# A change to a kernel

A Trainium2 kernel in raw Bass. Each change is traced through the code before it is run; then its result is given, and at the end why.

## The inputs

From the reference program:

~~~python
D_MODEL = 1024
BATCH = 1
SEQ = 256
DEPTH = 2
GRID_W = 64
CTX_LEN = 256
HEAD_DIM = 64
D_CONV = 512
CONV_K = 31
NA_HEADS = 8
NA_MAX_ROWS = 8
NA_COLS = 16
WA_HEADS = 8
WA_KV_HEADS = 2
WA_WINDOW = 128
WA_BLOCK = 128
ROPE_BASE = 10000.0
EPS = 1e-6
D_NA = NA_HEADS * HEAD_DIM
D_WA = WA_HEADS * HEAD_DIM
D_WA_KV = WA_KV_HEADS * HEAD_DIM
SPLIT_SIZES = (2 * D_CONV, D_CONV, D_NA, D_NA, D_NA, D_NA, D_WA, D_WA_KV, D_WA_KV, D_WA, 3 * D_MODEL)
D_IN = sum(SPLIT_SIZES)
SPLIT_POINTS = tuple(int(v) for v in np.cumsum(SPLIT_SIZES)[:-1])
SPLIT_STARTS = (0,) + SPLIT_POINTS
NSA_HEADS = 8
NSA_GROUPS = 2
CMP_BLOCK = 32
CMP_STRIDE = 16
CMP_HIDDEN = 256
SEL_BLOCK = 64
SEL_TOPK = 8
NSA_WINDOW = 512
SWA_HEADS = 8
SWA_GROUPS = 2
SWA_WINDOW = 128
FOX_HEADS = 8
FOX_GATE_BIAS = 3.0
Q_BLOCK = 128
REL_BUCKETS = 32
REL_MAX_DIST = 128
D_FF = 2816
N_BRANCH = 3
LN_EPS = 1e-5
DN_ALPHA = (2 * DEPTH) ** 0.25
DN_BETA = (8 * DEPTH) ** -0.25
W_A = NSA_HEADS * HEAD_DIM
def setup_inputs(seed=0):
    out = dict(first_inputs(seed))
    for name, value in second_inputs(seed + 1).items():
        if name != "x":
            out[name + "_2"] = value
    return out
def setup_inputs(seed=0):
    import zlib
    import numpy as np
    out = dict(_drawn_inputs(seed))
    spreads = {}
    factors = {'ctx': 3.548,
     'norm_g': 8.0,
     'b_ada': 5.718,
     'conv_b': 8.0,
     'cln_g': 8.0,
     'cln_b': 8.0,
     'na_q_norm': 8.0,
     'na_k_norm': 8.0,
     'na_rpb': 8.0,
     'wa_q_norm': 8.0,
     'wa_k_norm': 8.0,
     'wa_sink': 8.0,
     'cmp_pe_k_2': 8.0,
     'cmp_pe_v_2': 7.578,
     'cmp_k_w1_2': 3.358,
     'cmp_k_w2_2': 3.446,
     'swa_sinks_2': 8.0,
     'fox_b_f_2': 64.0,
     'b_gate_2': 64.0}
    for name, (base, spread) in spreads.items():
        noise = np.random.default_rng([zlib.crc32(name.encode()), seed]).standard_normal(out[name].shape)
        drawn = base * np.exp(spread * noise) if base else spread * noise
        out[name] = jnp.asarray(drawn.astype(out[name].dtype))
    for name, factor in factors.items():
        out[name] = (out[name] * factor).astype(out[name].dtype)
    return out
~~~

## The kernel

This version passes the check below. Parts that the changes do not touch are left out, as marked.

~~~python
from contextlib import ExitStack
import numpy as np
import concourse.bass as bass
from concourse import mybir
F32 = mybir.dt.float32
F32R = mybir.dt.float32r
ALU = mybir.AluOpType
ACT = mybir.ActivationFunctionType
AX = mybir.AxisListType
P = 128
D = 1024
KT = D // P
S = 256
# ... lines 14 to 22 left out
CB = 16
# ... lines 24 to 38 left out
ADA_CHUNKS = 12
ADA_FIRST = 8
# ... lines 41 to 54 left out
    at, out = 0, {}
# ... lines 56 to 67 left out
VECS, N_VEC = _columns([
# ... lines 69 to 76 left out
        self.sem, self.n = sem, 0
def build(nc, wstream, xT, ctxT, cT, consts, vecs, rpb, rel, out):
    ctx = ExitStack()
    with ctx:
        names = {}
        def sb(name, shape, dt=F32, stack=ctx, side="left"):
            names[name] = names.get(name, 0) + 1
            if names[name] > 1:
                name = f"{name}_{names[name]}"
            return stack.enter_context(nc.sbuf_tensor(name, shape, dt, side=side))
        def count(name):
            return Count(ctx.enter_context(nc.semaphore(name)))
        ring = sb("ring", [P, RING, CB * P])
        w_hi = sb("w_hi", [P, 2, CB * P], F32R)
# ... lines 91 to 98 stand in the diff
        vec = sb("vec", [P, DEPTH, N_VEC])
        psum = ctx.enter_context(nc.psum_tensor("psum", [P, 4096], F32))
        def const(name, rows=P):
            a, b = CONSTS[name]
            return cst[0:rows, a:b]
        def par(layer, name):
            a, b = VECS[name]
            return vec[:, layer, a:b]
        landed = [count("landed_even"), count("landed_odd")]
        hi_done = count("hi_done")
        split_done = count("split_done")
        chunk_done = count("chunk_done")
        acc_free = count("acc_free")
        loaded = count("loaded")
        step = count("step")
# ... lines 114 to 119 stand in the diff
        tile_done = count("tile_done")
        updated = count("updated")
        centred = count("centred")
        squared = count("squared")
        rooted = count("rooted")
        scaled_x = count("scaled_x")
        affine = count("affine")
        upper = count("upper")
        lower = count("lower")
# ... lines 129 to 144 left out
        g0 = [0]
# ... lines 146 to 152 left out
        def round_next(act, i, s):
            c = g0[0] + s + 1
            act.wait_ge(landed[c % 2].sem, 16 * (c // 2 + i + 1))
            if c > 1 or not isinstance(i, int) or i:
                act.wait_ge(chunk_done.sem, c - 1 + 2 * i)
            for half in range(2):
                round_half(act, c, i, half)
        def round_half(act, c, i, half):
            h = slice(half * HALF, (half + 1) * HALF)
            act.activation(w_hi[:, c % 2, h], ring[:, (c + 2 * i) % RING, h], ACT.Copy).then_inc(hi_done.sem, 1)
# ... lines 163 to 166 left out
        def rest_half(dve, c, i, half):
            h = slice(half * HALF, (half + 1) * HALF)
            dve.wait_ge(hi_done.sem, 2 * c + 1 + half + 4 * i)
            dve.tensor_tensor(w_lo[:, c % 2, h], ring[:, (c + 2 * i) % RING, h],
                              w_hi[:, c % 2, h].bitcast(F32), ALU.subtract).then_inc(split_done.sem, 1)
# ... lines 172 to 189 left out
        def acc(s, n, at=0):
            a = 2048 * ((g0[0] + s) % 2) + at
            return psum[:, a:a + n]
        def pe_half(pe, i, s, half):
            pe.wait_ge(split_done.sem, 2 * (g0[0] + s) + 1 + half + 4 * i)
        def pe_acc(pe, i, s):
            c = g0[0] + s
            if c > 1 or not isinstance(i, int) or i:
                pe.wait_ge(acc_free.sem, c - 1 + 2 * i)
        def three(pe, o, w_cols, c, hi, lo, first, last):
            pe.matmul(o, w_hi[:, c, w_cols], hi, start=first, stop=False)
            pe.matmul(o, w_hi[:, c, w_cols], lo, start=False, stop=False)
            return pe.matmul(o, w_lo[:, c, w_cols], hi, start=False, stop=last)
        def pe_columns(pe, i, s, hi, lo, tok, kt=KT, before=None, out=None, half_read=None):
            if out is None:
                pe_acc(pe, i, s)
                out = acc(s, CB // kt * tok)
            c = (g0[0] + s) % 2
            for m in range(CB // kt):
                for k in range(kt):
                    n = m * kt + k
                    if n % (CB // 2) == 0:
                        pe_half(pe, i, s, 2 * n // CB)
                    if before and m == 0:
                        before(k)
                    mm = three(pe, out[:, m * tok:m * tok + tok], slice(n * P, n * P + P), c, hi(k), lo(k), k == 0,
# ... lines 216 to 221 stand in the diff
            pe_half(pe, 0, 0, 1)
            for k in range(KT):
                before(k)
                for m in range(2):
                    mm = three(pe, acc(0, tok, m * 512), slice((m * KT + k) * P, (m * KT + k + 1) * P), g0[0] % 2,
                               hi(k), lo(k), k == 0, k == KT - 1)
            mm.then_inc(chunk_done.sem, 1)
        def pe_rows(pe, i, s, tok, cols):
            pe_acc(pe, i, s)
            c = (g0[0] + s) % 2
            for t in range(tok // P):
                for k in range(KT):
                    if t == 0 and k % (KT // 2) == 0:
                        pe_half(pe, i, s, 2 * k // KT)
                    o = acc(s, cols, t * 256)
                    w = slice(k * 256, k * 256 + cols)
                    hi, lo = x_hi[:, k, t * P:t * P + P], x_lo[:, k, t * P:t * P + P]
                    pe.matmul(o, hi, w_hi[:, c, w], start=k == 0, stop=False)
                    pe.matmul(o, lo, w_hi[:, c, w], start=False, stop=False)
                    mm = pe.matmul(o, hi, w_lo[:, c, w], start=False, stop=k == KT - 1)
            mm.then_inc(chunk_done.sem, 1)
        def pe_stacked(pe, i, s, o, both, first, last):
            c = (g0[0] + s) % 2
            for k in range(KT):
                if k % (KT // 2) == 0:
                    pe_half(pe, i, s, 2 * k // KT)
# ... lines 248 to 250 left out
            mm.then_inc(chunk_done.sem, 1)
# ... lines 252 to 255 left out
        def start_stage(c_in):
            with nc.Block() as block:
# ... lines 258 to 264 left out
                def _(act):
                    act.dma_start(c_in[:], cT).then_inc(loaded.sem, 16)
                    act.wait_ge(landed[0].sem, 16)
                    for half in range(2):
                        h = slice(half * HALF, (half + 1) * HALF)
                        act.activation(w_hi[:, 0, h], ring[:, 0, h], ACT.Copy).then_inc(hi_done.sem, 1)
                    act.wait_ge(loaded.sem, 16)
                    act.activation(c_in[:], c_in[:], ACT.Silu).then_inc(step.sem, 1)
# ... lines 273 to 290 left out
        def modulation(dve, o, b_ada, at, turned_to, m0):
# ... lines 292 to 296 left out
            dve.wait_ge(modulated.sem, m0 + 1)
            dve.tensor_tensor(o, v[:, :, 2:4], o, ALU.add).then_inc(modulated.sem, 1)
# ... lines 299 to 303 left out
        def mod_stage(mod, rows, tables):
            r0, lb, t0, m0 = rooted.n, loaded.n, rows_turned.n, modulated.n
            with nc.Block() as block:
                @block.sync
                def _(sp):
                    sp.wait_ge(read.sem, read.n + 2)
# ... lines 310 to 312 left out
                def _(pe):
                    turn_rows(pe, rows, 2 * KT, 0)
                    pe.matmul(psum[0:2 * HEADS, 2048:2048 + 511], tables[0][:], tables[1][:], start=True, stop=True
                              ).then_inc(read.sem, 1)
                @block.scalar
                def _(act):
                    inverse_root(act, psum[:, 1024:1024 + 2 * S], rs[:], eps_col, r0)
                    act.wait_ge(read.sem, read.n + 1)
                    act.activation(tables[2][:], psum[0:2 * HEADS, 2048:2048 + 511], ACT.Copy).then_inc(read.sem, 1)
# ... lines 322 to 334 left out
        def ada_stage(rows, scratch, tables):
# ... lines 336 to 339 left out
            with nc.Block() as block:
# ... lines 341 to 373 left out
                def _(act):
                    act.preload_act_table_set("natural_log")
                    for j in range(n):
                        i, s = j // 2, j % 2
                        round_next(act, i, s)
                        act.wait_ge(chunk_done.sem, g0[0] + s + 1 + 2 * i)
# ... lines 380 to 396 left out
        def inverse_root(act, mean_square, rs, eps, done):
            act.activation(rs, mean_square, ACT.Ln, bias=eps).then_inc(rooted.sem, 1)
            act.wait_ge(rooted.sem, done + 1)
# ... lines 400 to 403 left out
        def model_norm(mod, scales, scratch):
            m0, u0, l0, s0 = mixed.n, upper.n, lower.n, scaled_x.n
            def act_steps(act):
                for k in range(KT):
# ... lines 408 to 411 left out
                    o.then_inc(mixed.sem, 1)
                round_next(act, 0, 0)
            def pool_steps(pool):
                for k in range(KT):
                    pool.wait_ge(mixed.sem, m0 + k + 1)
                    pool.tensor_copy(x_hi[:, k, :], scratch(k)).then_inc(upper.sem, 1)
            def dve_steps(dve):
                for n in range(KT + 3):
# ... lines 420 to 422 left out
                    if k >= 0:
                        dve.wait_ge(upper.sem, u0 + k + 1)
                        dve.tensor_tensor(x_lo[:, k, :], scratch(k), x_hi[:, k, :].bitcast(F32), ALU.subtract
                                          ).then_inc(lower.sem, 1)
# ... lines 427 to 429 left out
            n = Norm(None, act_steps, dve_steps, lambda pe, k: pe.wait_ge(lower.sem, l0 + k + 1))
            n.pool = pool_steps
            return n
        class Moments:
# ... lines 434 to 452 left out
            def act(self, act, c):
                act.preload_act_table_set("natural_log")
                if self.more:
                    act.wait_ge(landed[c % 2].sem, 16 * (c // 2 + 1))
                    act.wait_ge(chunk_done.sem, c - 1)
# ... lines 458 to 471 left out
        def layer_norm(layer, which):
            gains, biases = par(layer, f"ln{which}_g"), par(layer, f"ln{which}_b")
            r0, s0, u0, l0 = rooted.n, scaled_x.n, upper.n, lower.n
# ... lines 475 to 477 left out
            def act_steps(act):
# ... lines 479 to 482 left out
                for k in range(KT):
                    act.wait_ge(lower.sem, l0 + k + 1)
                    act.activation(src(k), src(k), ACT.Identity, bias=biases[:, k:k + 1]).then_inc(affine.sem, 1)
            def dve_steps(dve):
                dve.wait_ge(rooted.sem, r0)
                for n in range(KT + 2):
# ... lines 489 to 492 left out
                    if 0 <= k < KT:
                        dve.wait_ge(upper.sem, u0 + k + 1)
                        dve.scalar_tensor_tensor(out=x_lo[:, k, 0:S], in0=src(k), scalar=biases[:, k:k + 1],
                                                 in1=x_hi[:, k, 0:S].bitcast(F32), op0=ALU.add, op1=ALU.subtract
                                                 ).then_inc(lower.sem, 1)
# ... lines 498 to 500 left out
            return Norm(None, act_steps, dve_steps, lambda pe, k: pe.wait_ge(lower.sem, l0 + k + 1))
# ... lines 502 to 514 left out
        class Attention:
# ... lines 516 to 589 left out
            def dve(self, dve, t):
# ... lines 591 to 625 left out
                if 0 <= v < self.U:
                    n, gate = self.steps[v]["n"], self.steps[v].get("gate")
# ... lines 628 to 634 left out
                if v in self.ends and self.halves:
                    pair = self.steps[v]["pair"]
                    hi, lo = self.dst(pair)
# ... lines 638 to 645 left out
            def act_turned(self, act, t):
                v = t - self.LAG_T
                if 0 <= v < self.U:
# ... lines 649 to 654 left out
                    act.activation(self.probT[0:w, v % self.TURNS, :, 0:n],
                                   psum[0:w, at:at + wide].rearrange("p (h k) -> p h k", h=2)[:, :, 0:n],
                                   ACT.Copy).then_inc(turned_sb.sem, 1)
            def act_exp(self, act, t):
# ... lines 659 to 672 left out
                if self.halves and v in self.ends:
                    pair = self.steps[v]["pair"]
                    hi, _lo = self.dst(pair)
                    act.wait_ge(summed.sem, self.at(summed, v))
                    act.activation(hi, self.out(pair)[:, 0:hi.shape[1]], ACT.Copy).then_inc(taken_hi.sem, 1)
        def attention_buffers(st, keys, turned_at=None, side="left"):
# ... lines 679 to 681 left out
        def merge_stage(layer, branches, y, sg, prod, op_hi, op_lo, tok, take_out, halves):
# ... lines 683 to 691 left out
            if later:
                first, gates = 2, ADA_CHUNKS - ADA_FIRST
# ... lines 694 to 705 left out
            u0, l0, m0, a0, w0 = upper.n, lower.n, mixed.n, added.n, gpart.n
# ... lines 707 to 754 left out
            with nc.Block() as block:
# ... lines 756 to 892 left out
                def _(dve):
                    def y_lower(part, m):
                        dve.wait_ge(upper.sem, u0 + 3 * per_branch + part + 1)
                        dve.tensor_tensor(x_lo[:, m, 0:tok], y[:, m, 0:tok], x_hi[:, m, 0:tok].bitcast(F32),
                                          ALU.subtract).then_inc(lower.sem, 1)
                    inner = 0
                    for j, (kind, b, i) in enumerate(seq):
# ... lines 900 to 918 left out
                        if kind == "gate":
# ... lines 920 to 923 left out
                            dve.tensor_tensor(branches[b][:, m, 0:tok], branches[b][:, m, 0:tok], prod[:, m, 0:tok],
                                              ALU.mult).then_inc(mixed.sem, 1)
                        if (kind, i) == ("merge", 0):
                            for h in range(2):
                                m = slice(2 * h, 2 * h + 2)
                                dve.wait_ge(upper.sem, u0 + per_branch * b + h + 1)
                                dve.tensor_tensor(op_lo[:, m, 0:tok], branches[b][:, m, 0:tok],
                                                  op_hi[:, m, 0:tok].bitcast(F32), ALU.subtract
                                                  ).then_inc(lower.sem, 1)
                        if kind == "proj":
# ... lines 934 to 936 left out
                            dve.wait_ge(chunk_done.sem, g0[0] + j + 1)
                            if b:
                                dve.wait_ge(mixed.sem, m0 + 2 * b + 2)
# ... lines 940 to 948 left out
                            for piece in range(2 if b else 0):
# ... lines 950 to 955 left out
                                dve.tensor_tensor(dest, dest, prod[:, m, 0:tok], ALU.add).then_inc(added.sem, 1)
# ... lines 957 to 1008 left out
        def block1(layer):
            tok = 2 * S if layer == 0 else S
            sets = tok // S
            with ExitStack() as st:
# ... lines 1013 to 1040 left out
                with ExitStack() as st2:
# ... lines 1042 to 1047 left out
                    def take_out(dve, j, i, out):
                        dve.wait_ge(chunk_done.sem, g0[0] + j + 1)
# ... lines 1050 to 1062 left out
        def glu_stage(layer, cpad, glu_gate, tok, norm, na_bias):
# ... lines 1064 to 1068 left out
            with nc.Block() as block:
# ... lines 1070 to 1080 left out
                def _(pe):
                    hi, lo = model_operand(tok)
# ... lines 1083 to 1099 left out
                def _(act):
                    norm.act(act)
                    for j in range(n):
                        if j:
                            round_next(act, j // 2, j % 2)
                        act.wait_ge(chunk_done.sem, g0[0] + j + 1)
# ... lines 1106 to 1122 left out
                def _(dve):
                    norm.dve(dve)
                    for j in range(n):
                        if j:
                            rest_next(dve, j // 2, j % 2)
                        if j >= 2:
                            m = slice(2 * j - 4, 2 * j - 2)
                            dve.wait_ge(acc_free.sem, g0[0] + j + 1)
                            for w in range(sets):
                                v = cpad[:, m, w, PAD:PAD + S]
                                dve.tensor_tensor(v, v, glu_gate[:, m, w * S:w * S + S], ALU.mult
                                                  ).then_inc(read.sem, 1)
# ... lines 1135 to 1174 left out
        def qkv_stage(layer, tok, conv, nq, nk, nv, wq, wk, wv, tmp, st):
# ... lines 1176 to 1195 left out
            with nc.Block() as block:
# ... lines 1197 to 1228 left out
                def _(act):
                    for j, (gain, t, o) in enumerate(plan):
                        round_next(act, j // 2, j % 2)
                        act.wait_ge(chunk_done.sem, g0[0] + j + 1)
                        if gain is None:
                            a = acc(j % 2, 1024).rearrange("p (t c) -> p t c", t=4)[:, :, 0:o.shape[2]]
                            act.activation(o, a, ACT.Copy).then_inc(acc_free.sem, 1)
                        else:
                            a = acc(j % 2, 2 * t).rearrange("p (m t) -> p m t", m=2)
                            act.wait_ge(read.sem, d0 + 4)
# ... lines 1239 to 1250 left out
                def _(dve):
                    first = VECS["na_q"][0]
                    for a in (0, 2):
                        dve.tensor_scalar(gains[:, a:a + 1], vec[:, layer, first + a:first + a + 1], DH ** -0.5,
                                          None, ALU.mult).then_inc(read.sem, 1)
                        dve.tensor_copy(gains[:, a + 1:a + 2], vec[:, layer, first + a + 1:first + a + 2]
                                        ).then_inc(read.sem, 1)
# ... lines 1258 to 1269 left out
                def _(pool):
                    def norm(e):
# ... lines 1272 to 1280 left out
                    def finish(e):
# ... lines 1282 to 1285 left out
                        pool.tensor_tensor(q, q, sines[:], ALU.add).then_inc(finished.sem, 1)
# ... lines 1287 to 1309 left out
        def steps_of(tok, q, k, group, vals, bias, sink, pair0):
            steps = []
            for pair in range(4):
                for tile in range(tok // P):
                    h = (2 * pair, 2 * pair + 1)
                    first = 0 if tile < 2 else S
# ... lines 1316 to 1324 left out
        def attend_both(layer, tok, conv, nq, nk, nv, na_bias, wq, wk, wv):
            with ExitStack() as st:
# ... lines 1327 to 1332 left out
                a = Attention(near + window, lambda pair: (nq, wq)[pair // 4][:, pair % 4, 0:tok],
                              attention_buffers(st, 2 * S))
                with nc.Block() as block:
# ... lines 1336 to 1340 left out
                    def _(dve):
                        cuts = [len(conv.order) - conv.LATER + round(conv.LATER * t / a.U) for t in range(a.U + 1)]
# ... lines 1343 to 1346 left out
                    @block.scalar
                    def _(act):
                        for t in range(a.length):
                            a.act_turned(act, t)
                            a.act_exp(act, t)
        for layer in range(DEPTH):
            block1(layer)
# ... lines 1354 to 1360 stand in the diff
                parted.n += 2
# ... lines 1362 to 1368 stand in the diff
                    sp.dma_start(rel_bias[:, h:h + HEADS, :], bass.AP(
# ... lines 1370 to 1383 stand in the diff
                if part:
                    dve.wait_ge(mixed.sem, self.m0 + 4)
                    m = const("cmp_mask").rearrange("p (t c) -> p t c", t=2).unsqueeze(1).to_broadcast(
                        [P, HEADS, 2, NC_CMP])
                    dve.tensor_tensor(cmp_bias[:, :, 1, :], rel_bias[:, 0:HEADS, 31:256:16], m[:, :, 1, :], ALU.add)
                    dve.tensor_tensor(cmp_bias[:, :, 0, 0:7], rel_bias[:, 0:HEADS, 159:256:16], m[:, :, 0, 0:7],
                                      ALU.add)
                    dve.tensor_copy(cmp_bias[:, :, 0, 7:], m[:, :, 0, 7:]).then_inc(step.sem, 1)
        def ffn_stage(layer, norm, more=True, bias=None):
            lead = 2 if bias else 1
            at = S if bias else 0
            up, down = FFN_UP_CHUNKS, FFN_DOWN_CHUNKS
            order = [(m + (5 if (g0[0] + up - 1) % 2 else 1)) % KT for m in range(KT)]
            moments = Moments(order, 512 * order[0] + S, more)
            d0, v0 = tile_done.n, updated.n
# ... lines 1399 to 1408 stand in the diff
                def pairs_of(eng, chunk, between=None):
                    for i in range(lead):
                        chunk(i, 0)
                        chunk(i, 1)
                        if between:
                            between(eng, i)
                    with eng.Fori(lead, up // 2) as i:
                        chunk(i, 0)
                        chunk(i, 1)
                with nc.Block() as block:
                    @block.sync
                    def _(sp):
                        if bias:
                            bias.sync(sp)
# ... lines 1423 to 1434 stand in the diff
                            pe_half(pe, up // 2 + i, s, 1)
                            pe.wait_ge(lower.sem, l0 + 2 * s + 2 + 4 * i)
                            for m in order:
                                o = psum[:, 512 * m:512 * m + S]
                                for k in range(2):
                                    kt = 4 * i + 2 * s + k
                                    b = (k * KT + m) * P
                                    mm = three(pe, o, slice(b, b + P), c, h_hi[:, kt, :], h_lo[:, kt, :], False, k == 1)
                                mm.then_inc((chunk_done if m == order[-1] else tile_done).sem, 1)
                        def chunk(i, s, start):
                            c = (g0[0] + s) % 2
                            for k in range(2):
                                pe_half(pe, up // 2 + i, s, k)
                                kt = 4 * i + 2 * s + k
                                pe.wait_ge(lower.sem, l0 + 2 * s + k + 1 + 4 * i)
                                for m in order:
                                    if start and k == 0 and m == order[-2]:
                                        pe.wait_ge(acc_free.sem, g0[0] + up)
                                    b = (k * KT + m) * P
                                    o = psum[:, 512 * m:512 * m + S]
                                    pe.matmul(o, w_hi[:, c, b:b + P], h_hi[:, kt, :], start=start and k == 0,
                                              stop=False)
                                    pe.matmul(o, w_hi[:, c, b:b + P], h_lo[:, kt, :], start=False, stop=False)
                                    mm = pe.matmul(o, w_lo[:, c, b:b + P], h_hi[:, kt, :], start=False, stop=False)
                            mm.then_inc(chunk_done.sem, 1)
                        pe.wait_ge(acc_free.sem, g0[0] + up - 1)
# ... lines 1461 to 1467 left out
                    @block.scalar
                    def _(act):
                        if norm:
                            norm.act(act)
                        def chunk(i, s):
                            if not (norm and first(i, s)):
# ... lines 1474 to 1480 stand in the diff
                            round_next(act, i, 1)
                        round_next(act, (up + down) // 2, 0)
                        moments.act(act, g0[0] + up + down + 1)
                    @block.vector
                    def _(dve):
                        if norm:
                            norm.dve(dve)
# ... lines 1488 to 1497 stand in the diff
                        with dve.Fori(up // 2, (up + down) // 2) as i:
                            rest_next(dve, i, 0)
                            rest_next(dve, i, 1)
                        rest_next(dve, (up + down) // 2, 0)
                        dve.wait_ge(affine.sem, x0)
                        for n, m in enumerate(order):
                            if n < KT - 1:
                                dve.wait_ge(tile_done.sem, d0 + n + 1)
                            else:
                                dve.wait_ge(chunk_done.sem, g0[0] + up + down)
                            o = dve.scalar_tensor_tensor(out=x[:, m, 0:S], in0=x[:, m, 0:S], scalar=DN_ALPHA,
                                                         in1=psum[:, 512 * m:512 * m + S], op0=ALU.mult, op1=ALU.add)
# ... lines 1510 to 1513 left out
                        moments.dve(dve, g0[0] + up + down + 1)
                    @block.gpsimd
                    def _(pool):
                        def chunk(i, s):
                            j = 2 * i + s
                            pool.wait_ge(acc_free.sem, g0[0] + s + 1 + 2 * i)
                            pool.tensor_copy(h_hi[:, j, :], hid[:, s, :]).then_inc(upper.sem, 1)
                            pool.wait_ge(upper.sem, h0 + s + 1 + 2 * i)
                            pool.tensor_tensor(h_lo[:, j, :], hid[:, s, :], h_hi[:, j, :].bitcast(F32),
# ... lines 1523 to 1528 stand in the diff
            updated.n += KT - 1
            used(up + down)
        def mix_stage(layer):
            with ExitStack() as st:
                kv_cmp, prod = x[:, 0:4, S:], x[:, 0:4, S:]
                v_c = x[:, 4:8, S:]
                kkf = (x_hi[:, 0:4, S:], x_lo[:, 0:4, S:])
                qb = (x_hi[:, 4:8, S:], x_lo[:, 4:8, S:])
                qa = [sb("qa", [P, 4, S], F32R, stack=st) for _ in range(2)]
                v_b = sb("v_b", [P, 2, 160], stack=st, side="right")
# ... lines 1539 to 1542 left out
                with ExitStack() as st2:
# ... lines 1544 to 1553 left out
                    qc = [sb("qc", [P, 4, S], F32R, stack=st, side="right") for _ in range(2)]
# ... lines 1555 to 1573 left out
        def woven(steps, halves, extra=()):
            out, done = [], 0
# ... lines 1576 to 1582 left out
        def pe_half_columns(pe, j, half, hi, lo, kt, place, middle, before=None):
# ... lines 1584 to 1595 left out
        def pe_half_rows(pe, j, t, cols, middle):
# ... lines 1597 to 1601 left out
            for k in range(KT):
# ... lines 1603 to 1605 left out
                hi, lo = x_hi[:, k, t * P:t * P + P], x_lo[:, k, t * P:t * P + P]
# ... lines 1607 to 1641 left out
        def round_ahead(act, j, half):
            c = g0[0] + j + 1
            if half == 0:
                act.wait_ge(landed[c % 2].sem, 16 * (c // 2 + 1))
                act.wait_ge(chunk_done.sem, c - 1)
            round_half(act, c, 0, half)
        def attend_and_project(a, forget, plan):
# ... lines 1649 to 1654 left out
            with nc.Block() as block:
# ... lines 1656 to 1659 left out
                def _(pe):
                    hi, lo = model_operand(S)
                    split = SplitSteps(pe, a)
                    for what, j, half in items:
# ... lines 1664 to 1667 left out
                        else:
# ... lines 1669 to 1673 left out
                            if half:
                                mm.then_inc(chunk_done.sem, 1)
                @block.scalar
                def _(act):
                    def take(j):
                        kind, o, scale = plan[j]
                        act.wait_ge(chunk_done.sem, g0[0] + j + 1)
                        act.wait_ge(acc_free.sem, g0[0] + j)
                        if kind == "r":
                            act.activation(o, result(j)[:, :, 0:o.shape[2]], ACT.Copy).then_inc(acc_free.sem, 1)
                        else:
                            act.activation(o[0], result(j), ACT.Copy, scale=scale).then_inc(upper.sem, 1)
# ... lines 1686 to 1712 left out
        def attend_and_merge(a, branches, y, sg, prod, bias, moments):
# ... lines 1714 to 1720 left out
            u0, l0, a0, p0 = upper.n, lower.n, added.n, parted.n
# ... lines 1722 to 1731 left out
            with nc.Block() as block:
# ... lines 1733 to 1736 left out
                def _(pe):
                    hi, lo = model_operand(S)
                    split = SplitSteps(pe, a)
                    for what, j, half in items:
# ... lines 1741 to 1752 left out
                        elif kind == "out":
                            def y_made(k):
                                if k in (0, 4, 6) and i == 0:
                                    pe.wait_ge(lower.sem, l0 + (0, 4, 6).index(k) + 1)
# ... lines 1757 to 1760 left out
                        if half:
                            mm.then_inc(chunk_done.sem, 1)
# ... lines 1763 to 1766 left out
                def _(act):
                    def y_upper(m):
                        act.activation(x_hi[:, m, 0:S], y[:, m, :], ACT.Copy, scale=0.5).then_inc(upper.sem, 1)
                    def take(j):
                        kind, b, i = seq[j]
                        if kind == "merge":
                            act.wait_ge(chunk_done.sem, g0[0] + j + 1)
# ... lines 1774 to 1784 left out
                    def half_chunk(j, half):
# ... lines 1786 to 1788 left out
                        if (j, half) == (last_proj, 1):
                            act.wait_ge(chunk_done.sem, g0[0] + j)
# ... lines 1791 to 1795 left out
                def _(dve):
                    def y_lower(part, m):
                        dve.wait_ge(upper.sem, u0 + part + 1)
                        dve.scalar_tensor_tensor(out=x_lo[:, m, 0:S], in0=y[:, m, :], scalar=0.5,
                                                 in1=x_hi[:, m, 0:S].bitcast(F32), op0=ALU.mult, op1=ALU.subtract
                                                 ).then_inc(lower.sem, 1)
                    def take(j):
                        kind, b, i = seq[j]
                        if kind == "out":
                            xs = x[:, 2 * i:2 * i + 2, 0:S]
                            dve.wait_ge(chunk_done.sem, g0[0] + j + 1)
                            dve.scalar_tensor_tensor(out=xs, in0=xs, scalar=DN_ALPHA,
                                                     in1=acc(j, 2 * S).rearrange("p (m t) -> p m t", m=2),
                                                     op0=ALU.mult, op1=ALU.add).then_inc(acc_free.sem, 1)
# ... lines 1810 to 1812 left out
                        dve.wait_ge(chunk_done.sem, g0[0] + j + 1)
# ... lines 1814 to 1822 left out
                        for piece in range(2 if b else 0):
# ... lines 1824 to 1829 left out
                            dve.tensor_tensor(dest, dest, prod[:, m, :], ALU.add).then_inc(added.sem, 1)
# ... lines 1831 to 1845 left out
                    for m in range(2):
                        xs = x[:, KT - 2 + m, 0:S]
                        dve.wait_ge(*((tile_done.sem, tile_done.n + 1), (chunk_done.sem, g0[0] + n))[m])
                        dve.scalar_tensor_tensor(out=xs, in0=xs, scalar=DN_ALPHA, in1=acc(n - 1, S, 512 * m),
                                                 op0=ALU.mult, op1=ALU.add).then_inc((updated, acc_free)[m].sem, 1)
# ... lines 1851 to 1859 left out
        def project_and_compress(layer, plan, norm, kkc, vc, v_b, gates, st):
            flat = sb("flat", [P, 4, CMP_T // 2, NC_CMP], stack=st)
            sb("half_line", [P, HALF_LINE], stack=st)
            both = sb("both", [P, 2, CMP_T // 2, P], F32R, stack=st)
# ... lines 1864 to 1877 left out
            with nc.Block() as block:
                @block.sync
                def _(sp):
                    def double(t, done):
                        sp.dma_start(t[high, 0:4:2], t[low, 0:4:2]).then_inc(done.sem, 16)
                        sp.dma_start(t[low, 1:4:2], t[high, 1:4:2]).then_inc(done.sem, 16)
# ... lines 1884 to 1931 left out
                def _(act):
                    norm.act(act)
                    for j, (kind, o, scale) in enumerate(plan):
                        if j:
                            round_next(act, j // 2, j % 2)
                        act.wait_ge(chunk_done.sem, g0[0] + j + 1)
                        act.wait_ge(acc_free.sem, g0[0] + j)
                        a = result(j)
                        if kind == "r":
                            act.activation(o, a[:, :, 0:o.shape[2]], ACT.Copy).then_inc(acc_free.sem, 1)
                        elif kind == "kk":
                            act.activation(o[0], a, ACT.Copy, scale=scale).then_inc(upper.sem, 1)
                        else:
                            t = o if kind == "kv" else o[0]
                            act.activation(t[low, 0:4:2], a[low], ACT.Copy).then_inc(copied.sem, 1)
                            act.activation(t[high, 1:4:2], a[high], ACT.Copy
                                           ).then_inc((acc_free if kind == "kv" else upper).sem, 1)
                        if j == 4:
                            act.wait_ge(read.sem, rb + 16)
                            act.wait_ge(gpart.sem, gb + 1)
                            for w in range(2):
                                for g in range(2):
                                    act.activation(both[:, w, :, g * NC_CMP:(g + 1) * NC_CMP], flat[:, 2 * w + g, :, :],
                                                   ACT.Copy).then_inc(hpart.sem, 1)
                    for j in range(m):
# ... lines 1957 to 1960 left out
                        if j % 2:
                            act.wait_ge(chunk_done.sem, g0[0] + n + j + 1)
# ... lines 1963 to 1971 left out
                def _(dve):
                    def flatten():
                        dve.wait_ge(doubled.sem, d0 + 32)
                        for w in range(4):
                            pe_ = par(layer, "pe_k" if w < 2 else "pe_v")
                            for a in range(2):
                                r = slice(a * DH, a * DH + DH)
                                for half in range(2):
# ... lines 1980 to 1982 left out
                                    dve.tensor_tensor(flat[r, w, tp, :], src,
                                                      pe_[r, tp].unsqueeze(2).to_broadcast([DH, 8, NC_CMP]), ALU.add
                                                      ).then_inc(read.sem, 1)
# ... lines 1986 to 2103 left out
        def nsa_steps(qs, kkc, kks, kkw, v_sw, vc, gates):
            steps = []
            for pair in range(4):
                g = pair // 2
                h = (2 * pair, 2 * pair + 1)
                for qt in range(2):
                    common = dict(q=[a[:, pair, qt * P:qt * P + P] for a in qs], at=qt * P, pair=pair)
                    def gate(n):
# ... lines 2112 to 2115 left out
                    for n, kk in enumerate((kks, kkw)):
                        steps.append(dict(common, k=[a[:, g, 0:P * (qt + 1)] for a in kk], n=P * (qt + 1),
# ... lines 2118 to 2120 left out
                                          first=False, last=n == 1, gate=gate(n + 1)))
# ... lines 2122 to 2210 left out
        at, main = n, 0
        for b, (gate, proj) in zip((1, 2, 0), ((N_GATE, "w_proj_b"), (W_GATE, "w_proj_c"), (A_GATE, "w_proj_a"))):
# ... lines 2213 to 2346 left out
~~~

## The check

Each version is built for the chip and then run in the instruction-level simulator with its race detector on. The run must end, and the outputs must be finite and agree with the reference within bounds. A version can fail by a data race, a semaphore race, a deadlock, NaN or inf, wrong values, a read of memory that it has not written, or a refusal by the build. The simulator fills memory that was never written with NaN and refuses most reads of bytes that still belong to an earlier tile. The race detector takes semaphore waits and drains, with what follows from them, as order. Queue order serves between TensorE's matmuls and transposes, except in the row-tile case below; on another engine it does not order a compute instruction's write after an earlier compute instruction's read, whatever the distance. It also counts as data races, when nothing orders them, two engines on one PSUM bank and 32-partition quadrant, reads included; two matmuls from different row tiles of one tiling mode into one bank and quadrant; and two Pool instructions in which different Q7 cores both read or both write the same 16 partitions, the cores being counted from each operand's start partition. A wait on an engine's compute instruction covers its earlier compute instructions. Most reads of SBUF or PSUM bytes last written under another tensor's name are refused, padding included.

## Change 1, to the kernel above

~~~diff
--- before.py
+++ after.py
@@ -91,8 +91,8 @@
         w_lo = sb("w_lo", [P, 2, CB * P], F32R)
         x = sb("x", [P, KT, 2 * S])
         sb("half_line", [P, HALF_LINE])
-        x_hi = sb("x_hi", [P, KT, 2 * S], F32R)
-        x_lo = sb("x_lo", [P, KT, 2 * S], F32R)
+        x_both = sb("x_both", [P, 2, KT, 2 * S], F32R)
+        x_hi, x_lo = x_both[:, 0], x_both[:, 1]
         sb("half_line", [P, HALF_LINE])
         sb("quarter_line", [P, HALF_LINE // 2], side="right")
         cst = sb("cst", [P, N_RESIDENT])
@@ -114,6 +114,9 @@
         read = count("read")
         mixed = count("mixed")
         gpart = count("gpart")
+        gate_summed = count("gate_summed")
+        up_summed = count("up_summed")
+        tails_taken = count("tails_taken")
         hpart = count("hpart")
         lpart = count("lpart")
         conv_step = count("conv_step")
@@ -216,6 +219,22 @@
                                k == kt - 1)
                     if half_read and n == CB // 2 - 1:
                         mm.then_inc(half_read.sem, 1)
+            mm.then_inc(chunk_done.sem, 1)
+        def pe_both_halves(pe, i, s, at, before=None):
+            c = (g0[0] + s) % 2
+            pe_acc(pe, i, s)
+            if before:
+                pe_half(pe, i, s, 1)
+            for n in range(CB):
+                k, m = divmod(n, 2) if before else (n % KT, n // KT)
+                if before:
+                    before(k)
+                elif k == 0:
+                    pe_half(pe, i, s, m)
+                w = slice((m * KT + k) * P, (m * KT + k + 1) * P)
+                o = acc(s, 2 * S, 2 * S * m)
+                pe.matmul(o, w_hi[:, c, w], x_both[:, :, k, at:at + S], start=k == 0, stop=False)
+                mm = pe.matmul(o[:, 0:S], w_lo[:, c, w], x_hi[:, k, at:at + S], start=False, stop=k == KT - 1)
             mm.then_inc(chunk_done.sem, 1)
         def pe_side_by_side(pe, hi, lo, before, tok=S):
             pe_acc(pe, 0, 0)
@@ -1354,7 +1373,7 @@
         rel_bias = sb("rel_bias", [P, 2 * HEADS, 256])
         cmp_bias = sb("cmp_bias", [P, HEADS, 2, NC_CMP])
         class RelBias:
-            BANKS = (1, 2, 3, 5, 6, 7)
+            BANKS = (2, 3, 6, 7)
             def __init__(self):
                 self.lb, self.f0, self.m0, self.b = loaded.n, parted.n, mixed.n, step.n
                 loaded.n += 32
@@ -1362,7 +1381,7 @@
                 mixed.n += HEADS
                 step.n += 1
             def bank(self, k):
-                at = 512 * self.BANKS[k % 6]
+                at = 512 * self.BANKS[k % 4]
                 return psum[:, at:at + 512]
             def sync(self, sp):
                 for h in (0, HEADS):
@@ -1370,14 +1389,14 @@
                         table.tensor, h * 511, [[1, P], [511, HEADS], [1, 256]])).then_inc(loaded.sem, 16)
             def pe(self, pe, part):
                 pe.wait_ge(loaded.sem, self.lb + 32)
-                for k in (range(6), range(6, 8))[part]:
+                for k in (range(4), range(4, 8))[part]:
                     if part:
-                        pe.wait_ge(mixed.sem, self.m0 + k - 5)
+                        pe.wait_ge(mixed.sem, self.m0 + k - 3)
                     mm = pe.matmul(self.bank(k), const("flip"), rel_bias[:, 2 * k:2 * k + 2, :], start=True, stop=True)
                 mm.then_inc(parted.sem, 1)
             def dve(self, dve, part):
                 dve.wait_ge(parted.sem, self.f0 + part + 1)
-                for k in (range(6), range(6, 8))[part]:
+                for k in (range(4), range(4, 8))[part]:
                     dve.tensor_tensor(rel_bias[:, 2 * k:2 * k + 2, :], self.bank(k).rearrange("p (h k) -> p h k", h=2),
                                       const("causal" if k < 4 else "causal_band").unsqueeze(1).to_broadcast(
                                           [P, 2, 256]), ALU.add).then_inc(mixed.sem, 1)
@@ -1399,10 +1418,12 @@
             def tile_ready(n):
                 return (updated.sem, v0 + n + 1) if n < KT - 1 else (acc_free.sem, g0[0] + up + down)
             r0, h0, l0, x0 = read.n, upper.n, lower.n, affine.n
+            gs0, us0, tt0 = gate_summed.n, up_summed.n, tails_taken.n
             with ExitStack() as st:
                 h_hi = sb("h_hi", [P, FT, S], F32R, stack=st)
                 h_lo = sb("h_lo", [P, FT, S], F32R, stack=st)
                 gate = sb("gate", [P, 2, S], stack=st)
+                tail = sb("tail", [P, 2, 2, S], stack=st)
                 hid = sb("hid", [P, 2, S], stack=st)
                 def first(i, s):
                     return isinstance(i, int) and (i, s) == (0, 0)
@@ -1423,12 +1444,8 @@
                         each_chunk(sp, min(up + down, CHUNKS + 1 - RING - g0[0]), lambda i, s: load_one(sp, i, s))
                     @block.tensor
                     def _(pe):
-                        hi, lo = (lambda k: x_hi[:, k, at:at + S]), (lambda k: x_lo[:, k, at:at + S])
                         def up_chunk(i, s):
-                            if norm and first(i, s):
-                                pe_side_by_side(pe, hi, lo, lambda k: norm.before(pe, k))
-                            else:
-                                pe_columns(pe, i, s, hi, lo, S)
+                            pe_both_halves(pe, i, s, at, norm and first(i, s) and (lambda k: norm.before(pe, k)))
                         pairs_of(pe, up_chunk, bias and bias.pe)
                         def last_chunk(i, s):
                             c = (g0[0] + s) % 2
@@ -1474,7 +1491,10 @@
                                 round_next(act, i, s)
                             act.wait_ge(chunk_done.sem, g0[0] + s + 1 + 2 * i)
                             act.wait_ge(acc_free.sem, g0[0] + s - 1 + 2 * i)
-                            act.activation(gate[:, s, :], acc(s, S), ACT.Silu).then_inc(read.sem, 1)
+                            act.activation(tail[:, s, :, :], acc(s, 4 * S).rearrange("p (m a t) -> p m a t", m=2, a=2)[:, :, 1, :],
+                                           ACT.Copy).then_inc(tails_taken.sem, 1)
+                            act.wait_ge(gate_summed.sem, gs0 + s + 1 + 2 * i)
+                            act.activation(gate[:, s, :], gate[:, s, :], ACT.Silu).then_inc(read.sem, 1)
                         pairs_of(act, chunk)
                         with act.Fori(up // 2, (up + down) // 2) as i:
                             round_next(act, i, 0)
@@ -1488,10 +1508,14 @@
                         def chunk(i, s):
                             if not (norm and first(i, s)):
                                 rest_next(dve, i, s)
+                            dve.wait_ge(lower.sem, l0 + s - 1 + 2 * i)
+                            dve.wait_ge(tails_taken.sem, tt0 + s + 1 + 2 * i)
+                            for m, (o, done) in enumerate(((gate, gate_summed), (hid, up_summed))):
+                                dve.tensor_tensor(o[:, s, :], acc(s, S, 2 * S * m), tail[:, s, m, :], ALU.add
+                                                  ).then_inc(done.sem, 1)
+                            dve.wait_ge(up_summed.sem, us0 + s + 1 + 2 * i)
                             dve.wait_ge(read.sem, r0 + s + 1 + 2 * i)
-                            dve.wait_ge(lower.sem, l0 + s - 1 + 2 * i)
-                            up_at = 512 if norm and first(i, s) else S
-                            dve.scalar_tensor_tensor(out=hid[:, s, :], in0=acc(s, S, up_at), scalar=0.5,
+                            dve.scalar_tensor_tensor(out=hid[:, s, :], in0=hid[:, s, :], scalar=0.5,
                                                      in1=gate[:, s, :], op0=ALU.mult, op1=ALU.mult
                                                      ).then_inc(acc_free.sem, 1)
                         pairs_of(dve, chunk, bias and bias.dve)
@@ -1523,6 +1547,9 @@
                                                ALU.subtract).then_inc(lower.sem, 1)
                         pairs_of(pool, chunk)
             read.n += up
+            gate_summed.n += up
+            up_summed.n += up
+            tails_taken.n += up
             upper.n += up
             lower.n += up
             tile_done.n += KT - 1
~~~

### Trace

1. The diff, hunk by hunk.
 - `x_hi` and `x_lo` become views of one tensor, `x_both [P, 2, KT, 2*S]`.
 - Three semaphores are new: `gate_summed`, `up_summed`, `tails_taken`.
 - `pe_both_halves` is new: a 512-column moving operand, with output `acc(s, 2*S, 2*S*m)`.
 - `RelBias.BANKS` goes from six banks to (2, 3, 6, 7), with its part ranges and waits.
 - In `ffn_stage`, `tail [P,2,2,S]` is new and the semaphore bases are recorded.
 - PE up chunks all go through `pe_both_halves`.
 - ACT copies the tails, waits for the sum, then applies Silu in place on `gate`.
 - DVE adds the two halves into `gate` and `hid`, then multiplies in place.
 - The totals of the three semaphores rise by `up`.

2. `x_both`. Are the bytes written under the same name before the read? All writers use `x_hi[...]` or `x_lo[...]`, which are now both `x_both`. In the normed first chunk `before(k)` waits `lower >= l0 + k + 1`, and the `x_lo` write itself waited on `upper` for `x_hi`, so both halves of k are there. The size is 2*8*512*4 = 32 KiB, as before. The moving pattern steps 4096 elements between halves and stays in the partition. Closed.

3. `pe_both_halves` arithmetic. For chunk c, `acc` starts at 2048*(c%2). m=0 covers columns 0..511 of it, one bank; m=1 covers 512..1023, the next bank. So an even chunk fills banks 0 and 1, an odd chunk banks 4 and 5. Each matmul is 512 fp32, which the Trainium skill's PSUM page gives as the limit of one bank. `start` at k=0 clears that bank, and each bank holds one group. Columns 0..255 get w_hi·x_hi + w_lo·x_hi, and 256..511 get w_hi·x_lo. Their sum is the old three-product result. The weight columns (m*8+k)*128 match the halves awaited: m=0 lies below 1024, m=1 above. With `before`, `pe_half(..., 1)` waits for both halves. The values close.

4. RelBias. There are 16 heads at 2 per bank, so k = 0..7. Part 0 runs k=0..3 on banks 2, 3, 6, 7; part 1 reuses them, with k=4 waiting `mixed >= m0+1` and k=7 `m0+4`. DVE raises `mixed` four times in part 0, after chunks 0 and 1, while PE reaches part 1 after chunks 2 and 3. There is no cycle, and the banks avoid 0, 1, 4, 5. The compression step waits `m0+4`, which still covers heads 0..7. Closed.

5. ACT and DVE slots in the up loop. For chunk j, ACT waits `chunk_done` g0+j+1 and `acc_free` g0+j-1 (chunk j-2 released), then writes `tail[:, s]`. DVE read that tail slot before the increment for j-2, so the overwrite is ordered. DVE waits `tails_taken` tt0+j+1, so ACT has left the banks before DVE reads them. The `gate` overwrite follows the same `acc_free` chain, and the `hid` overwrite waits `lower` l0+j-1, which covers Pool's reads of chunk j-2. The in-place multiply waits `up_summed` us0+j+1 and `read` r0+j+1. Each add has one PSUM input and one SBUF input, which is legal. j=0, j=10 and j=21 give the same relations. ACT waits for `gate_summed` only after posting `tails_taken`, so no deadlock appears.

6. Release of PSUM between up chunks. The multiply that raises `acc_free` follows both adds, and DVE's wait on `up_summed` makes them complete. PE's `pe_acc` for chunk j waits for chunk j-2. Two banks per parity are therefore safe inside the up phase.

7. Entry to the down phase. Up tiles number 2*22 = 44, two per chunk, so `up` = 22. The last up chunk is g0+up-1. `order` starts at 5 if that number is odd, otherwise at 1. For odd the order is 5, 6, 7, 0, 1, 2, 3, 4; for even it is 1, 2, ..., 7, 0. Formerly the last up chunk lay in bank 4 (odd) or bank 0 (even) alone, as the removed `acc(s, S, up_at)` with `up_at = S` shows. It now fills banks 4 and 5, or 0 and 1. Is `order[0]`, bank 5 or 1, released before the down phase writes it?

8. The waits before that write. PE executes `pe.wait_ge(acc_free.sem, g0[0] + up - 1)`, which covers chunks up to index up-2 only. The wait for the last, `acc_free >= g0+up`, comes at `if start and k == 0 and m == order[-2]`, after six tiles: in the odd case banks 5, 6, 7, 0, 1, 2 are written first. `pe.wait_ge(lower.sem, l0 + 1)` concerns hidden tile 0. `pe_half(pe, up//2, 0, 0)` waits `split_done` 2*(g0+up)+1.

9. Does that `split_done` order it indirectly? DVE's `chunk(i, s)` for index up-1 calls `rest_next` first, which makes the split of chunk up, and only afterwards waits `tails_taken` and reads `acc(s, S, 512)`. ACT likewise calls `round_next` before waiting `chunk_done` and copying the tails. Both reads come later than the increments PE has seen, so these give no order.

10. The clash, odd case. PE posts `chunk_done` g0+up and goes straight to the down phase. ACT, released by that same count, starts reading banks 4 and 5 for the tail copy, and DVE follows with bank 5 for `hid`. PE meanwhile issues `pe.matmul(o, ..., start=True)` into bank 5, columns 0..255, the bytes DVE is to read. The even case is the same with bank 1. The Trainium skill's PSUM page makes two engines in one bank and quadrant a collision even at disjoint columns. The left-out lines after the wait are unchanged and show nothing further; the printed waits do not cover this bank.

11. Weighing. The new `tail` adds 4 KiB; the total cannot be formed because constants are left out. Wrong values may also follow, since a `start` write lands on the up sum, but the unordered access is met first and exists on every schedule. The forecast is a data race on bank 5 or 1 at the first down chunk, against the ACT and DVE reads of the last up chunk.

Verdict before the run: it fails with a data race (chance of passing: 5 in 100).

### Result

The version failed with a data race.

~~~text
PsumBankConflict: PSUM bank conflict (core 0): Activation READ(psum) and the earlier PE WRITE(psum) both use PSUM bank 5, partitions 0-31, and nothing orders them: the earlier instruction is PE instruction #6287 and engine Activation is only synchronized with PE instructions through #6284.
Prior Instruction I-10519 :  PE Matmult out=[dt.float32@psum_set+2560:[[4096, 128], [1, 256]]] in=[dt.float32r@h_hi_set:[[5632, 128], [1, 256]], dt.float32r@w_lo_set+640:[[4096, 128], [1, 128]]] start_tensor_calc=False stop_tensor_calc=False tile_size=(128, 128) tile_position=(0, 0) 
Current Instruction I-10979 : ACT Activation wait:S[acc_free]>=R[Activation_tmp_10923] out=[dt.float32@tail_set+512:[[1024, 128], [1, 512]]] in=[dt.float32@psum_set+2304:[[4096, 128], [512, 2], [1, 256]], 0, 1, 0] func=ActivationFunctionType.Copy  update:S[tails_taken]++1
~~~

## Trying a fix

Step 10 found it: PE #6287 (psum_set+2560, bank 5) races the ACT tail copy (psum_set+2304), synchronized only through #6284. PE's entry wait must reach `g0[0] + up`; shifting `order` would also move the Moments bank.

~~~diff
--- before.py
+++ after.py
@@ -1475,5 +1475,5 @@
                                     mm = pe.matmul(o, w_lo[:, c, b:b + P], h_hi[:, kt, :], start=False, stop=False)
                             mm.then_inc(chunk_done.sem, 1)
-                        pe.wait_ge(acc_free.sem, g0[0] + up - 1)
+                        pe.wait_ge(acc_free.sem, g0[0] + up)
                         chunk(0, 0, True)
                         chunk(0, 1, False)
~~~

The increment to g0 + up follows both DVE sums and, through `tails_taken`, the ACT copy, so both banks are released before any down tile in either parity. It depends only on up-phase matmuls and a weight split that PE has already made possible, so no cycle appears. No count or space changes. The remaining risk is a second fault, hidden by this one, in the second `ffn_stage` or in left-out lines. Chance of passing: 88 in 100.

The patched version passed the check.

The run confirms the cause and the patch together (the patched version was not run on a chip). The patch cures the fault with more order than needed: five of the six tiles outside the last chunk's two banks give up their overlap with its ACT and DVE reads, and the later wait is redundant. "must reach" is too strong, since `order` could put both banks last. "depends only on" is false: the increment also needs ACT, DVE and Pool's `lower`.

## Why change 1 failed

Within one Block of this kernel, PE may write a bank and quadrant that ACT or DVE read earlier in that Block only after a wait that covers those reads. In the kernel before the change, the last up chunk filled bank 4 or bank 0 alone. That bank is `order[-1]`, behind the wait at `order[-2]`.

A chip could give wrong results: the Trainium skill's PSUM page says that two engines in one bank and quadrant at the same time raise `PSUM_COLLISION`, and that colliding reads mostly return wrong data.

The trace in hindsight. The forecast was right. Steps 7, 8 and 10 decided it. In step 3, "Each matmul is 512 fp32" is false of the `w_lo` matmul, which writes `o[:, 0:S]`, 256 columns; the step's sums and its bank limit still hold. Step 9 rests on the left-out body of `rest_next`; the printed position of the call and `rest_half` support it, and the message settles that nothing orders this pair. The DVE clash in step 10 and the wrong sum in step 11 are likely but were not shown as separate failures; the patched version waits for the last `acc_free` before the first down tile, so it has neither.

To carry over. When a change widens a chunk's PSUM output from one bank to two, recheck the next phase's tile order against its waits: each newly used bank must come after the wait that covers its last reader.
